# A change to a kernel

A Trainium2 kernel in Tile. Each change is traced through the code before it is run; then its result is given, and at the end why.

## The inputs

From the reference program:

~~~python
D_MODEL = 2048
BATCH = 1
SEQ = 256
DEPTH = 2
N_A_LAYERS = DEPTH // 2
N_B_LAYERS = DEPTH - N_A_LAYERS
CHUNK = 128
A_WIDTH = D_MODEL
A_GROUPS = 8
A_GROUP_DIM = A_WIDTH // A_GROUPS
HEAD_DIM = 64
N_Q_HEADS = D_MODEL // HEAD_DIM
N_KV_HEADS = 4
Q_PER_KV = N_Q_HEADS // N_KV_HEADS
WINDOW = 128
ROPE_THETA = 10000.0
D_FF = 4 * D_MODEL
LN_EPS = 1e-5
DEEPNORM_ALPHA = (2.0 * DEPTH) ** 0.25
DEEPNORM_BETA = (8.0 * DEPTH) ** -0.25
kernel_name = "yoco_sgu_swa_sink_deepnorm_trunk"
_drawn_inputs = setup_inputs
def setup_inputs(seed: int = 0) -> dict:
    key = jax.random.key(seed)
    ks = jax.random.split(key, 20)
    f32 = jnp.float32
    def nrm(k, shape, scale):
        return jax.random.normal(k, shape, f32) * scale
    x = jax.random.normal(ks[0], (BATCH, SEQ, D_MODEL), f32)
    a_w_in = nrm(ks[1], (N_A_LAYERS, D_MODEL, 2 * A_WIDTH), D_MODEL ** -0.5)
    a_b_in = nrm(ks[2], (N_A_LAYERS, 2 * A_WIDTH), 0.02)
    a_ln_v_g = 1.0 + nrm(ks[3], (N_A_LAYERS, A_WIDTH), 0.02)
    a_ln_v_b = nrm(ks[4], (N_A_LAYERS, A_WIDTH), 0.02)
    a_w_s = nrm(ks[5], (N_A_LAYERS, A_GROUPS, CHUNK, CHUNK), CHUNK ** -0.5)
    a_b_s = 1.0 + nrm(ks[6], (N_A_LAYERS, A_GROUPS, CHUNK), 0.1)
    a_w_out = nrm(ks[7], (N_A_LAYERS, A_WIDTH, D_MODEL), DEEPNORM_BETA * A_WIDTH ** -0.5)
    w_k = nrm(ks[8], (D_MODEL, N_KV_HEADS * HEAD_DIM), D_MODEL ** -0.5)
    w_v = nrm(ks[9], (D_MODEL, N_KV_HEADS * HEAD_DIM), DEEPNORM_BETA * D_MODEL ** -0.5)
    kv_w = jnp.concatenate([w_k, w_v], axis=-1)
    kv_b = nrm(ks[10], (2 * N_KV_HEADS * HEAD_DIM,), 0.02)
    b_w_q = nrm(ks[11], (N_B_LAYERS, D_MODEL, N_Q_HEADS * HEAD_DIM), D_MODEL ** -0.5)
    b_b_q = nrm(ks[12], (N_B_LAYERS, N_Q_HEADS * HEAD_DIM), 0.02)
    b_sinks = nrm(ks[13], (N_B_LAYERS, N_Q_HEADS), 1.0)
    b_w_o = nrm(ks[14], (N_B_LAYERS, N_Q_HEADS * HEAD_DIM, D_MODEL),
                DEEPNORM_BETA * (N_Q_HEADS * HEAD_DIM) ** -0.5)
    mlp_w_up = nrm(ks[15], (DEPTH, D_MODEL, D_FF), DEEPNORM_BETA * D_MODEL ** -0.5)
    mlp_w_down = nrm(ks[16], (DEPTH, D_FF, D_MODEL), DEEPNORM_BETA * D_FF ** -0.5)
    ln_g = 1.0 + nrm(ks[17], (DEPTH, 2, D_MODEL), 0.02)
    ln_b = nrm(ks[18], (DEPTH, 2, D_MODEL), 0.02)
    return {"x": x, "a_w_in": a_w_in, "a_b_in": a_b_in, "a_ln_v_g": a_ln_v_g,
            "a_ln_v_b": a_ln_v_b, "a_w_s": a_w_s, "a_b_s": a_b_s, "a_w_out": a_w_out,
            "kv_w": kv_w, "kv_b": kv_b, "b_w_q": b_w_q, "b_b_q": b_b_q,
            "b_sinks": b_sinks, "b_w_o": b_w_o, "mlp_w_up": mlp_w_up,
            "mlp_w_down": mlp_w_down, "ln_g": ln_g, "ln_b": ln_b}
def setup_inputs(seed=0):
    import zlib
    import numpy as np
    out = dict(_drawn_inputs(seed))
    spreads = {}
    factors = {'a_b_in': 8.0,
     'a_ln_v_g': 31.234,
     'a_ln_v_b': 31.882,
     'kv_b': 7.821,
     'b_b_q': 64.0,
     'b_sinks': 8.0,
     'a_b_s': 3.63,
     'b_w_q': 2.919}
    for name, (base, spread) in spreads.items():
        noise = np.random.default_rng([zlib.crc32(name.encode()), seed]).standard_normal(out[name].shape)
        drawn = base * np.exp(spread * noise) if base else spread * noise
        out[name] = __import__('jax').numpy.asarray(drawn.astype(out[name].dtype))
    for name, factor in factors.items():
        out[name] = (out[name] * factor).astype(out[name].dtype)
    return out
~~~

## The kernel

This version passes the check below.

~~~python
from contextlib import ExitStack
from functools import partial
import numpy as np
import concourse.bass as bass
import concourse.tile as tile
from concourse import mybir
from concourse._compat import with_exitstack
from concourse.masks import make_identity
F32 = mybir.dt.float32
F32R = mybir.dt.float32r
AF = mybir.ActivationFunctionType
ALU = mybir.AluOpType
AX = mybir.AxisListType
P = 128
S = 256
NT = S // P
D = 2048
NK = D // P
DFF = 4 * D
NFC = DFF // D
HD = 64
NQH = D // HD
NKV = 4
QPK = NQH // NKV
NG = 8
ALPHA = 4.0 ** 0.25
EPS = 1e-5
NEG = -3.0e38
TILE = 1024
RAW = 4
SLOTS = 5
EXTRA_SLOTS = 5
TAIL_LEAD = 6
TAIL_TURNS = (11, 12, 13, 13)
HEAD_LEAD = 4
HEAD_TURNS = (2, 3, 4, 5)
class Weights:
    def __init__(self, tc, pool, tiles):
        self.tc, self.nc, self.pool, self.tiles = tc, tc.nc, pool, tiles
        self.others = []
        self.borrowed, self.borrowed_from = [], 0
        self.raw, self.parts, self.held = {}, {}, []
        self.n_raw = self.n_split = self.n_used = 0
        self.free = {"w": SLOTS, "extra": 0}
        self.extra, self.extra_end = None, 0
        self.in_order = False
    def lend(self, pool, end):
        self.extra, self.extra_end = pool, end
        self.free["extra"] = EXTRA_SLOTS
    def borrow(self, tile, first):
        self.borrowed, self.borrowed_from = [(tile[:, i, 0], tile[:, i, 1]) for i in range(4)], first
    def _place(self, n):
        if n >= self.borrowed_from and self.borrowed:
            return "borrowed", *self.borrowed.pop(0)
        for kind, pool, bufs in (("extra", self.extra, EXTRA_SLOTS), ("w", self.pool, SLOTS)):
            left = self.extra_end - n
            if self.free[kind] and (0 < left <= EXTRA_SLOTS or left > 2 * EXTRA_SLOTS
                                    if kind == "extra" else not 0 < left <= EXTRA_SLOTS):
                self.free[kind] -= 1
                return kind, *(pool.tile([P, TILE], F32R, tag=f"w_{part}", bufs=bufs, name=f"w_{part}")
                               for part in ("hi", "lo"))
        return None
    def ahead(self, n_split=None):
        nc = self.nc
        n_split = len(self.tiles) if n_split is None else n_split
        while self.n_split < min(n_split, len(self.tiles)):
            place = self._place(self.n_split)
            if place is None:
                break
            kind, hi, lo = place
            self.load(self.n_split + 1)
            raw = self.raw.pop(self.n_split)
            for s in self.pieces(self.n_split):
                nc.scalar.copy(out=hi[:, s], in_=raw[:, s])
                sub = nc.vector.tensor_tensor(out=lo[:, s], in0=raw[:, s], in1=hi[:, s].bitcast(F32),
                                              op=ALU.subtract)
                if self.in_order:
                    self.tc.keep_in_program_order(sub)
            self.parts[self.n_split] = (hi, lo, kind)
            self.n_split += 1
    def pieces(self, n):
        return [slice(0, TILE // 2), slice(TILE // 2, TILE)] if n == 0 else [slice(0, TILE)]
    def load(self, n):
        while self.n_raw < min(n, len(self.tiles)):
            raw = self.pool.tile([P, TILE], F32, tag="w_raw", bufs=RAW, name="w_raw")
            for s in self.pieces(self.n_raw):
                self.dma(raw[:, s], self.tiles[self.n_raw][:, s])
            self.raw[self.n_raw] = raw
            self.n_raw += 1
            if self.others:
                self.dma(*self.others.pop(0))
    def dma(self, out, in_):
        self.tc.keep_in_program_order(self.nc.sync.dma_start(out=out, in_=in_))
    def get(self, ahead=None):
        n = self.n_used
        self.n_used += 1
        self.ahead(None if ahead is None else n + 1 + ahead)
        self.load(self.n_split + RAW)
        hi, lo, kind = self.parts.pop(n)
        self.held.append(kind)
        return hi, lo
    def release(self):
        kind = self.held.pop(0)
        if kind != "borrowed":
            self.free[kind] += 1
@with_exitstack
def trunk(ctx: ExitStack, tc: tile.TileContext, t, out):
    nc = tc.nc
    const = ctx.enter_context(tc.tile_pool(name="const", bufs=1))
    wpool = ctx.enter_context(tc.tile_pool(name="wpool", bufs=1))
    big = ctx.enter_context(tc.tile_pool(name="big", bufs=1))
    bc = ctx.enter_context(tc.tile_pool(name="bc", bufs=2))
    work = ctx.enter_context(tc.tile_pool(name="work", bufs=2))
    small = ctx.enter_context(tc.tile_pool(name="small", bufs=2))
    psum = ctx.enter_context(tc.tile_pool(name="psum", bufs=2, space=bass.MemoryType.PSUM))
    def tiles_of(name):
        w = t[name]
        return [w[i] for i in range(w.shape[0])]
    order = []
    ends = {}
    for name in ("win_v", "win_u", "wout", "mlp0", "kv", "wq", "wo", "mlp1"):
        order += (mlp_order(tiles_of("up" + name[3:]), tiles_of("down" + name[3:]))
                  if name.startswith("mlp") else tiles_of(name))
        ends[name] = len(order)
    weights = Weights(tc, wpool, order)
    ident = const.tile([P, P], F32, name="ident")
    make_identity(nc, ident)
    half = const.tile([P, 1], F32, name="half")
    nc.gpsimd.memset(half, -0.5)
    warm = const.tile([P, 1], F32, name="warm")
    nc.scalar.activation(out=warm, in_=half, func=AF.Gelu)
    zeros = work.tile([P, 512], F32, tag="part", name="zeros")
    nc.vector.memset(zeros, 0.0)
    for n in range(2):
        ps = psum.tile([P, 512], F32, tag="aux", name="ps_w")
        nc.tensor.matmul(out=ps, lhsT=zeros[:, 0:P], rhs=zeros, start=True, stop=True)
    def load_wide(name):
        c = bc.tile([P, D], F32, tag="wide", name=f"b_{name}")
        for s in (slice(0, D // 2), slice(D // 2, D)):
            weights.others.append((c[:, s], t[name][:, s].partition_broadcast(P)))
        return c
    def split(dst_hi, dst_lo, src):
        nc.scalar.copy(out=dst_hi, in_=src)
        nc.vector.tensor_tensor(out=dst_lo, in0=src, in1=dst_hi.bitcast(F32), op=ALU.subtract)
    def row_steps(stat, apart=False):
        if apart:
            ps = [psum.tile([P, 512], F32, tag="mm", name="ps_r") for tok in range(NT)]
        else:
            both = psum.tile([P, NT, 512], F32, tag="mm", name="ps_r")
            ps = [both[:, tok, :] for tok in range(NT)]
        def step(i, tok, hi, lo):
            for j in range(2):
                k = 2 * i + j
                wh, wl = hi[:, j * 512:(j + 1) * 512], lo[:, j * 512:(j + 1) * 512]
                xh = stat[:, k, tok * P:(tok + 1) * P]
                xl = stat[:, k, S + tok * P:S + (tok + 1) * P]
                first, last = k == 0, k == NK - 1
                nc.tensor.matmul(out=ps[tok], lhsT=xh, rhs=wh, start=first, stop=False)
                nc.tensor.matmul(out=ps[tok], lhsT=xh, rhs=wl, start=False, stop=False)
                nc.tensor.matmul(out=ps[tok], lhsT=xl, rhs=wh, start=False, stop=last)
        return ps, [partial(step, i) for i in range(NK // 2)]
    def rows_product(stat, fillers=None):
        ps, steps = row_steps(stat)
        for i, step in enumerate(steps):
            hi, lo = weights.get()
            for tok in range(NT):
                step(tok, hi, lo)
            weights.release()
            if fillers is not None:
                fillers(i)
        return ps
    def col_steps(stat):
        ps = psum.tile([P, 2, 2 * S], F32, tag="mm", name="ps_c")
        def step(i, tok, hi, lo):
            s = slice(0, S) if tok is None else slice(tok * P, (tok + 1) * P)
            def both(a):
                return a if tok is None else a.rearrange("p (h t) -> p h t", h=2)[:, :, s]
            for j in range(4):
                k = 4 * i + j
                for b in range(2):
                    w = slice(j * 256 + b * P, j * 256 + (b + 1) * P)
                    first, last = k == 0, k == NK - 1
                    def high():
                        nc.tensor.matmul(out=both(ps[:, b, :]), lhsT=hi[:, w], rhs=both(stat[:, k, :]),
                                         start=first, stop=last)
                    def low():
                        nc.tensor.matmul(out=ps[:, b, s], lhsT=lo[:, w], rhs=stat[:, k, s],
                                         start=False, stop=False)
                    for half in ((low, high) if last else (high, low)):
                        half()
        return ps, [partial(step, i) for i in range(NK // 4)]
    def cols_product(stat, fillers=None):
        ps, steps = col_steps(stat)
        for i, step in enumerate(steps):
            hi, lo = weights.get()
            step(None, hi, lo)
            weights.release()
            if fillers is not None:
                fillers(i)
        return ps
    turns = []
    def skewed(steps, lead, done=None, turn_at=()):
        held = []
        for i in range(len(steps) + lead):
            if i < len(steps):
                held.append(weights.get(1 if turns else None))
                steps[i](0, *held[-1])
                if i == len(steps) - 1 and done is not None:
                    done(0)
            if i >= lead:
                steps[i - lead](1, *held.pop(0))
                weights.release()
            for _ in range(turn_at.count(i)):
                turns.pop(0)()
        if done is not None:
            done(1)
    def gather_halves(ps, bias=None):
        part = work.tile([P, 2, S], F32, tag="part", name="part")
        if bias is None:
            nc.scalar.copy(out=part, in_=ps[:, :, S:])
        else:
            for b in range(2):
                nc.scalar.activation(out=part[:, b, :], in_=ps[:, b, S:], func=AF.Identity,
                                     bias=bias[:, b:b + 1])
        full = work.tile([P, 2, S], F32, tag="full", name="full")
        nc.vector.tensor_tensor(out=full, in0=ps[:, :, 0:S], in1=part, op=ALU.add)
        return full
    def stats_tile():
        return small.tile([P, NT, 4, 6], F32, tag="stats", name="stats")
    def moments(stats, tok):
        mv = small.tile([P, 2], F32, tag="mv", bufs=4, name="mv")
        nc.vector.bn_aggr(out=mv, in_=stats[:, tok])
        ve = small.tile([P, 1], F32, tag="ve", bufs=4, name="ve")
        nc.vector.tensor_scalar(out=ve, in0=mv[:, 1:2], scalar1=EPS, scalar2=None, op0=ALU.add)
        rstd = small.tile([P, 1], F32, tag="rstd", bufs=4, name="rstd")
        nc.gpsimd.tensor_tensor(out=rstd, in0=ve, in1=half, op=ALU.pow)
        return mv[:, 0:1], rstd
    def norm_rows(acc, stats, g, b, tok, done):
        mu, rstd = moments(stats, tok)
        shift = small.tile([P, 1], F32, tag="shift", bufs=4, name="shift")
        nc.vector.scalar_tensor_tensor(out=shift, in0=mu, scalar=-1.0, in1=rstd,
                                       op0=ALU.mult, op1=ALU.mult)
        for q in (3, 0, 1, 2):
            s = slice(q * 512, (q + 1) * 512)
            a = acc[:, tok, s]
            if q == 3:
                nc.scalar.activation(out=a, in_=a, func=AF.Identity, scale=rstd, bias=shift)
                nc.gpsimd.tensor_tensor(out=a, in0=a, in1=g[:, s], op=ALU.mult)
                nc.gpsimd.tensor_tensor(out=a, in0=a, in1=b[:, s], op=ALU.add)
            else:
                nc.vector.scalar_tensor_tensor(out=a, in0=a, scalar=mu, in1=g[:, s],
                                               op0=ALU.subtract, op1=ALU.mult)
                nc.vector.scalar_tensor_tensor(out=a, in0=a, scalar=rstd, in1=b[:, s],
                                               op0=ALU.mult, op1=ALU.add)
                done(q)
        done(3)
    def norm_transposed(acc, stats, g, b, xT, tok):
        def turn(q):
            pt = psum.tile([P, 4, P], F32, tag="aux", name="pt")
            for k in range(4):
                kk = slice((4 * q + k) * P, (4 * q + k + 1) * P)
                nc.tensor.transpose(out=pt[:, k, :], in_=acc[:, tok, kk], identity=ident)
            kk = slice(4 * q, 4 * q + 4)
            split(xT[:, kk, tok * P:(tok + 1) * P], xT[:, kk, S + tok * P:S + (tok + 1) * P], pt)
        norm_rows(acc, stats, g, b, tok, lambda q: turns.append(partial(turn, q)))
    def residual(acc, ps, n, stats, scale, toks=range(NT)):
        s = slice(n * 512, (n + 1) * 512)
        for tok in toks:
            nc.vector.scalar_tensor_tensor(out=acc[:, tok, s], in0=acc[:, tok, s], scalar=scale,
                                           in1=ps[tok], op0=ALU.mult, op1=ALU.add)
            if stats is not None:
                nc.vector.bn_stats(out=stats[:, tok, n, :], in_=acc[:, tok, s])
    def last_rows(x, stat, stats, scale, norm, norm_turns=True):
        ps, steps = row_steps(stat, apart=True)
        def done(tok):
            weights.in_order = True
            residual(x, ps, 3, stats, scale, [tok])
            norm(tok)
        skewed(steps, TAIL_LEAD, done, TAIL_TURNS if norm_turns else ())
    def borrow(tag, first):
        if first < len(order):
            weights.borrow(big.tile([P, 4, 2, TILE], F32R, tag=tag, name="lent"), first)
    def mlp(x, xT, norm, loads, tags, end):
        stats = stats_tile()
        x_tag, h_tag = tags
        for fc in range(NFC):
            def act(c, ps):
                full = gather_halves(ps)
                nc.vector.scalar_tensor_tensor(out=full, in0=full, scalar=0.0, in1=full,
                                               op0=ALU.max, op1=ALU.mult)
                split(hT[:, 2 * c:2 * c + 2, 0:S], hT[:, 2 * c:2 * c + 2, S:], full)
            c0 = 0
            if fc == 1:
                loads()
            if fc == 0:
                c0 = HEAD_LEAD // 4
                heads = [col_steps(xT) for _ in range(c0)]
                skewed([f for _, steps in heads for f in steps], HEAD_LEAD, turn_at=HEAD_TURNS)
            hT = big.tile([P, NK, 2 * S], F32R, tag=h_tag, name="hT")
            if fc == 0:
                for c in range(c0):
                    act(c, heads[c][0])
            for c in range(c0, NK // 2):
                act(c, cols_product(xT))
                if c == 2:
                    weights.in_order = False
            if fc == NFC - 1:
                borrow(x_tag, end)
            for n in range(4):
                st = stats if fc == NFC - 1 else None
                scale = ALPHA if fc == 0 else 1.0
                if n == 3 and fc == NFC - 1:
                    last_rows(x, hT, st, scale, partial(norm, stats, hT), end < len(order))
                else:
                    residual(x, rows_product(hT), n, st, scale)
    cos = const.tile([P, S], F32, name="cos")
    sin = const.tile([P, S], F32, name="sin")
    bk = const.tile([P, 2], F32, name="bk")
    bq = const.tile([P, NK], F32, name="bq")
    bvv = const.tile([P, NKV * HD], F32, name="bvv")
    sink = const.tile([P, NQH], F32, name="sink")
    mask = const.tile([P, 2 * P], F32, name="mask")
    nc.gpsimd.memset(mask, 0.0)
    nc.gpsimd.affine_select(out=mask, in_=mask, compare_op=ALU.is_gt, fill=NEG, base=0,
                            pattern=[[1, 2 * P]], channel_multiplier=-1)
    nc.gpsimd.affine_select(out=mask, in_=mask, compare_op=ALU.is_ge, fill=NEG, base=P,
                            pattern=[[-1, 2 * P]], channel_multiplier=1)
    x = big.tile([P, NT, D], F32, tag="xa", name="x")
    xT = big.tile([P, NK, 2 * S], F32R, tag="A", name="xT")
    with tc.tile_pool(name="gating", bufs=1) as gp:
        raw = gp.tile([P, NK, S], F32, tag="uT", name="raw")
        for q in range(8):
            for k in ([slice(0, 1), slice(1, 2)] if q == 0 else [slice(2 * q, 2 * q + 2)]):
                weights.dma(raw[:, k, :], t["xT"][:, k, :])
                if k.start == 0:
                    weights.load(1)
                split(xT[:, k, 0:S], xT[:, k, S:], raw[:, k, :])
            weights.ahead(q + 1)
            weights.load(q + 2)
        bv = gp.tile([P, NK, S], F32, tag="uT", name="bv").rearrange("p k s -> p (k s)")
        for n in range(4):
            s = slice(n * 512, (n + 1) * 512)
            weights.others.append((bv[:, s], t["b_in_v"][:, s].partition_broadcast(P)))
        bs = gp.tile([P, NG * P], F32, name="bs")
        wsT = gp.tile([P, NG, P], F32, name="wsT")
        lnv_g = bc.tile([P, D], F32, tag="wide", name="lnv_g")
        lnv_b = bc.tile([P, D], F32, tag="wide", name="lnv_b")
        bu = gp.tile([P, NK], F32, name="bu")
        weights.others.append((wsT, t["w_sT"]))
        for w, name in ((lnv_g, "lnv_g"), (lnv_b, "lnv_b")):
            for s in (slice(0, D // 2), slice(D // 2, D)):
                weights.others.append((w[:, s], t[name][:, s].partition_broadcast(P)))
        weights.others.append((bu, t["b_in_u"]))
        weights.others.append((bs, t["b_s"].partition_broadcast(P)))
        for b in range(NT):
            for s in (slice(0, D // 2), slice(D // 2, D)):
                weights.others.append((x[:, b, s], t["x"][b * P:(b + 1) * P, s]))
        weights.others += [(cos, t["cos"]), (sin, t["sin"]), (bk, t["b_k"]), (bq, t["b_q"]),
                           (bvv, t["b_v"].partition_broadcast(P)),
                           (sink, t["sinks"].partition_broadcast(P))]
        v = gp.tile([P, NT, D], F32, name="v")
        vstats = stats_tile()
        for n in range(4):
            ps = rows_product(xT)
            if n == 1:
                nc.gpsimd.affine_select(out=wsT, in_=wsT, compare_op=ALU.is_ge, fill=0.0, base=0,
                                        pattern=[[0, NG], [1, P]], channel_multiplier=-1)
            s = slice(n * 512, (n + 1) * 512)
            for tok in range(NT):
                tmp = work.tile([P, 512], F32, tag="part", name="tmp")
                nc.vector.tensor_tensor(out=tmp, in0=ps[tok], in1=bv[:, s], op=ALU.add)
                nc.scalar.activation(out=v[:, tok, s], in_=tmp, func=AF.Gelu)
                nc.vector.bn_stats(out=vstats[:, tok, n, :], in_=v[:, tok, s])
        def norm_v():
            for tok in range(NT):
                mu, rstd = moments(vstats, tok)
                for q in range(4):
                    s = slice(q * 512, (q + 1) * 512)
                    nc.vector.scalar_tensor_tensor(out=v[:, tok, s], in0=v[:, tok, s], scalar=mu,
                                                   in1=lnv_g[:, s], op0=ALU.subtract, op1=ALU.mult)
                    nc.vector.scalar_tensor_tensor(out=v[:, tok, s], in0=v[:, tok, s], scalar=rstd,
                                                   in1=lnv_b[:, s], op0=ALU.mult, op1=ALU.add)
        uT = gp.tile([P, NK, S], F32, tag="uT", name="uT")
        yT = big.tile([P, NK, 2 * S], F32R, tag="B", name="yT")
        def gate(g):
            ps = psum.tile([P, 2, NT, P], F32, tag="aux", name="ps_g")
            for b in range(2):
                for c in range(NT):
                    d = (2 * g + b) * P
                    nc.tensor.matmul(out=ps[:, b, c, :], lhsT=v[:, c, d:d + P], rhs=wsT[:, g, :],
                                     start=True, stop=True)
            sg = work.tile([P, 2 * NT, P], F32, tag="part", name="sg")
            nc.vector.tensor_tensor(
                out=sg, in0=ps.rearrange("p b c i -> p (b c) i"),
                in1=bs[:, g * P:(g + 1) * P].unsqueeze(1).to_broadcast([P, 2 * NT, P]), op=ALU.add)
            y = work.tile([P, 2, S], F32, tag="full", name="y")
            nc.vector.tensor_tensor(out=y, in0=sg.rearrange("p (b c) i -> p b (c i)", b=2),
                                    in1=uT[:, 2 * g:2 * g + 2, :], op=ALU.mult)
            split(yT[:, 2 * g:2 * g + 2, 0:S], yT[:, 2 * g:2 * g + 2, S:], y)
        for c in range(NK // 2):
            ps = cols_product(xT)
            full = gather_halves(ps)
            for b in range(2):
                kk = 2 * c + b
                nc.scalar.activation(out=uT[:, kk, :], in_=full[:, b, :], func=AF.Gelu,
                                     bias=bu[:, kk:kk + 1])
            if c == 0:
                norm_v()
            if c >= 2:
                gate(c - 2)
        gate(6)
        gate(7)
    stats = stats_tile()
    g0, b0 = load_wide("ln_g00"), load_wide("ln_b00")
    with tc.tile_pool(name="extra0", bufs=1) as extra:
        weights.lend(extra, ends["mlp0"])
        borrow("A", ends["wout"])
        for n in range(3):
            residual(x, rows_product(yT), n, stats, ALPHA)
        last_rows(x, yT, stats, ALPHA, lambda tok: norm_transposed(x, stats, g0, b0, yT, tok))
        kept = []
        def norm(stats, hT, tok):
            kept[2:] = [hT]
            norm_transposed(x, stats, *kept, tok)
        mlp(x, yT, norm, lambda: kept.extend((load_wide("ln_g01"), load_wide("ln_b01"))),
            ("B", "A"), ends["mlp0"])
        xT = kept[2]
    with tc.tile_pool(name="attn", bufs=2) as attn:
        def rope(ps, bias, out_, scale):
            full = gather_halves(ps, bias)
            swap = attn.tile([P, 2, S], F32, tag="swap", name="swap")
            for q in range(4):
                src, dst = slice((q ^ 1) * 32, (q ^ 1) * 32 + 32), slice(q * 32, q * 32 + 32)
                if q % 2:
                    nc.scalar.copy(out=swap[dst], in_=full[src])
                else:
                    nc.vector.tensor_copy(out=swap[dst], in_=full[src])
            both = [P, 2, S]
            for a, table in ((full, cos), (swap, sin)):
                nc.vector.scalar_tensor_tensor(out=a, in0=a, scalar=scale,
                                               in1=table.unsqueeze(1).to_broadcast(both),
                                               op0=ALU.mult, op1=ALU.mult)
            nc.vector.tensor_tensor(out=out_, in0=full, in1=swap, op=ALU.add)
        kr = attn.tile([P, 2, S], F32, bufs=1, name="kr")
        psk, steps = col_steps(xT)
        psv = psum.tile([P, NT, 512], F32, tag="mm", name="ps_v")
        def v_step(i, tok, hi, lo):
            for j in range(4):
                k = 4 * i + j
                wh, wl = hi[:, j * 256:(j + 1) * 256], lo[:, j * 256:(j + 1) * 256]
                o = psv[:, tok, 0:256]
                xh = xT[:, k, tok * P:(tok + 1) * P]
                xl = xT[:, k, S + tok * P:S + (tok + 1) * P]
                first, last = k == 0, k == NK - 1
                nc.tensor.matmul(out=o, lhsT=xh, rhs=wh, start=first, stop=False)
                nc.tensor.matmul(out=o, lhsT=xh, rhs=wl, start=False, stop=False)
                nc.tensor.matmul(out=o, lhsT=xl, rhs=wh, start=False, stop=last)
        skewed(steps, 4, turn_at=HEAD_TURNS)
        for i in range(NK // 4):
            hi, lo = weights.get()
            for tok in range(NT):
                v_step(i, tok, hi, lo)
            weights.release()
        weights.in_order = False
        rope(psk, bk, kr, 1.0)
        kT = attn.tile([P, NKV, S], F32, bufs=1, name="kT")
        for g in range(NKV):
            src = kr[(g % 2) * HD:(g % 2 + 1) * HD, g // 2, :]
            nc.vector.tensor_copy(out=kT[0:HD, g, :], in_=src)
            nc.scalar.copy(out=kT[HD:P, g, :], in_=src)
        vv = attn.tile([P, NT, NKV * HD], F32, bufs=1, name="vv")
        nc.vector.tensor_tensor(out=vv, in0=psv[:, :, 0:256],
                                in1=bvv.unsqueeze(1).to_broadcast([P, NT, NKV * HD]), op=ALU.add)
        oT = big.tile([P, NK, 2 * S], F32R, tag="B", name="oT")
        def attention(g, qT):
            units = [(0, 0, 8, 1), (1, 0, 4, 2), (1, 4, 4, 2)]
            st = {}
            def scores(u):
                n, h0, nh, nb = units[u]
                sc = psum.tile([P, 1024], F32, tag="aux", name="sc")
                w = nb * P
                for h in range(h0, h0 + nh):
                    r = slice((h % 2) * HD, (h % 2 + 1) * HD)
                    i = (h % 2) * (nh // 2) + (h - h0) // 2
                    nc.tensor.matmul(out=sc[:, i * w:(i + 1) * w],
                                     lhsT=qT[r, h // 2, n * P:(n + 1) * P], rhs=kT[r, g, 0:w],
                                     start=True, stop=True)
                p = attn.tile([P, nh, w], F32, tag="p", name="p")
                m = mask[:, 2 * P - w:].unsqueeze(1).to_broadcast([P, nh, w])
                nc.vector.tensor_tensor(out=p, in0=sc.rearrange("p (h k) -> p h k", h=nh), in1=m,
                                        op=ALU.add)
                sk = sink[:, g * QPK + h0:g * QPK + h0 + nh].rearrange("p (j r) -> p r j", r=2)
                top = small.tile([P, nh], F32, tag="top", bufs=3, name="top")
                nc.vector.reduce_max(out=top, in_=p, axis=AX.X)
                top2 = top.rearrange("p (r j) -> p r j", r=2)
                nc.vector.tensor_tensor(out=top2, in0=top2, in1=sk, op=ALU.max)
                es = small.tile([P, nh], F32, tag="es", bufs=3, name="es")
                nc.vector.tensor_tensor(out=es.rearrange("p (r j) -> p r j", r=2), in0=sk, in1=top2,
                                        op=ALU.subtract)
                nc.vector.tensor_scalar(out=top, in0=top, scalar1=-1.0, scalar2=None, op0=ALU.mult)
                den = small.tile([P, nh], F32, tag="den", bufs=3, name="den")
                for i in range(nh):
                    nc.scalar.activation(out=p[:, i, :], in_=p[:, i, :], func=AF.Exp,
                                         bias=top[:, i:i + 1], accum_out=den[:, i:i + 1])
                nc.scalar.activation(out=es, in_=es, func=AF.Exp)
                rinv = small.tile([P, nh], F32, tag="rinv", bufs=3, name="rinv")
                nc.vector.tensor_tensor(out=rinv, in0=den, in1=es, op=ALU.add)
                nc.vector.reciprocal(out=rinv, in_=rinv)
                st["p", u], st["rinv", u] = p, rinv
            def flip(u):
                n, h0, nh, nb = units[u]
                p = st["p", u]
                ps = psum.tile([P, 8, P], F32, tag="aux", name="ps_p")
                for i in range(nh):
                    for b in range(nb):
                        nc.tensor.transpose(out=ps[:, i * nb + b, :], in_=p[:, i, b * P:(b + 1) * P],
                                            identity=ident)
                pT = attn.tile([P, 8, P], F32, tag="pT", name="pT")
                nc.scalar.copy(out=pT[:, 0:4, :], in_=ps[:, 0:4, :])
                nc.vector.tensor_copy(out=pT[:, 4:8, :], in_=ps[:, 4:8, :])
                st["pT", u] = pT
            def values(u):
                n, h0, nh, nb = units[u]
                pT = st["pT", u]
                if h0 == 0:
                    st["o", n] = attn.tile([P, QPK, HD], F32, tag="o", name="o")
                ps = psum.tile([P, nh, HD], F32, tag="aux", name="ps_o")
                for h in range(nh):
                    i = (h % 2) * (nh // 2) + h // 2
                    for b in range(nb):
                        nc.tensor.matmul(out=ps[:, h, :], lhsT=pT[:, i * nb + b, :],
                                         rhs=vv[:, b, g * HD:(g + 1) * HD],
                                         start=b == 0, stop=b == nb - 1)
                r = st["rinv", u].rearrange("p (r j) -> p j r", r=2)
                nc.vector.tensor_tensor(
                    out=st["o", n][:, h0:h0 + nh, :].rearrange("p (j r) d -> p j r d", r=2),
                    in0=ps.rearrange("p (j r) d -> p j r d", r=2),
                    in1=r.unsqueeze(3).to_broadcast([P, nh // 2, 2, HD]), op=ALU.mult)
            def turn(n):
                ps = psum.tile([P, 4, P], F32, tag="aux", name="ps_t")
                o = st["o", n].rearrange("p h d -> p (h d)")
                for b in range(4):
                    nc.tensor.transpose(out=ps[:, b, :], in_=o[:, b * P:(b + 1) * P], identity=ident)
                s = slice(n * P, (n + 1) * P)
                split(oT[:, 4 * g:4 * g + 4, s], oT[:, 4 * g:4 * g + 4, S + n * P:S + (n + 1) * P], ps)
            return [lambda: scores(0), lambda: scores(1), lambda: flip(0), lambda: scores(2),
                    lambda: values(0), lambda: flip(1), lambda: turn(0), lambda: values(1),
                    lambda: flip(2), lambda: values(2), lambda: turn(1)]
        g0, b0 = load_wide("ln_g10"), load_wide("ln_b10")
        steps = []
        def do_step(_):
            for _ in range(2):
                if steps:
                    steps.pop(0)()
        for g in range(NKV):
            qT = attn.tile([P, 4, S], F32, tag="qT", name="qT")
            for c in range(2):
                ps = cols_product(xT, do_step)
                rope(ps, bq[:, 4 * g + 2 * c:4 * g + 2 * c + 2], qT[:, 2 * c:2 * c + 2, :], HD ** -0.5)
            while steps:
                steps.pop(0)()
            steps = attention(g, qT)
        stats = stats_tile()
        residual(x, rows_product(oT, do_step), 0, stats, ALPHA)
    extra = ctx.enter_context(tc.tile_pool(name="extra1", bufs=1))
    weights.lend(extra, ends["mlp1"])
    borrow("A", ends["wo"])
    for n in range(1, 3):
        residual(x, rows_product(oT), n, stats, ALPHA)
    last_rows(x, oT, stats, ALPHA, lambda tok: norm_transposed(x, stats, g0, b0, oT, tok))
    wide = []
    def norm_out(stats, hT, tok):
        def store(q):
            s = slice(q * 512, (q + 1) * 512)
            nc.sync.dma_start(out=out[tok * P:(tok + 1) * P, s], in_=x[:, tok, s])
        norm_rows(x, stats, *wide, tok, store)
    mlp(x, oT, norm_out, lambda: wide.extend((load_wide("ln_g11"), load_wide("ln_b11"))),
        ("B", "A"), ends["mlp1"])
def mlp_order(up, down):
    n_up, n_down = len(up) // NFC, len(down) // NFC
    order = []
    for fc in range(NFC):
        order += up[fc * n_up:(fc + 1) * n_up] + down[fc * n_down:(fc + 1) * n_down]
    return order
def row_tiles(w):
    k, n = w.shape
    return w.reshape(k // 256, 2, P, n // 512, 512).transpose(3, 0, 2, 1, 4).reshape(-1, P, TILE)
def col_tiles(w):
    k, n = w.shape
    return w.reshape(k // 512, 4, P, n // 256, 256).transpose(3, 0, 2, 1, 4).reshape(-1, P, TILE)
def by_partition(v):
    return v.reshape(-1, P).T
def tables():
    f32 = np.float32
    freq = f32(10000.0) ** (-np.arange(0, HD, 2, dtype=f32) / f32(HD))
    ang = np.arange(S, dtype=f32)[:, None] * freq[None, :]
    cos, sin = np.cos(ang).T, np.sin(ang).T
    return np.concatenate([cos] * 4).astype(f32), np.concatenate([-sin, sin] * 2).astype(f32)
def layout(i):
    a = {k: np.asarray(v) for k, v in i.items()}
    x = a["x"][0]
    d = {"x": x, "xT": x.reshape(S, NK, P).transpose(2, 1, 0)}
    d["win_v"], d["win_u"] = row_tiles(a["a_w_in"][0][:, D:]), col_tiles(a["a_w_in"][0][:, :D])
    d["wout"] = row_tiles(a["a_w_out"][0])
    kv, kb = a["kv_w"], NKV * HD
    d["kv"] = np.concatenate([col_tiles(kv[:, :kb]), col_tiles(kv[:, kb:])])
    d["wq"], d["wo"] = col_tiles(a["b_w_q"][0]), row_tiles(a["b_w_o"][0])
    for l in range(2):
        d[f"up{l}"] = col_tiles(a["mlp_w_up"][l])
        d[f"down{l}"] = np.concatenate(
            [row_tiles(a["mlp_w_down"][l][fc * D:(fc + 1) * D]) for fc in range(NFC)])
    d["b_in_v"], d["b_in_u"] = a["a_b_in"][:, D:], by_partition(a["a_b_in"][0, :D])
    d["lnv_g"], d["lnv_b"] = a["a_ln_v_g"], a["a_ln_v_b"]
    d["b_s"] = a["a_b_s"].reshape(1, NG * P)
    d["w_sT"] = a["a_w_s"][0].transpose(2, 0, 1)
    g, b = a["ln_g"], a["ln_b"]
    for l in range(2):
        for s in range(2):
            d[f"ln_g{l}{s}"], d[f"ln_b{l}{s}"] = g[l, s][None], b[l, s][None]
    d["cos"], d["sin"] = tables()
    d["b_k"], d["b_v"] = by_partition(a["kv_b"][:kb]), a["kv_b"][None, kb:]
    d["b_q"] = by_partition(a["b_b_q"][0])
    d["sinks"] = a["b_sinks"]
    return {k: np.ascontiguousarray(v) for k, v in d.items()}
def kernel(**inputs):
    import concourse.bacc as bacc
    from concourse.bass_utils import run_bass_kernel_spmd
    arrays = layout(inputs)
    nc = bacc.Bacc("TRN2", target_bir_lowering=False, num_devices=1)
    t = {k: nc.dram_tensor(f"in_{k}", v.shape, mybir.dt.from_np(v.dtype), kind="ExternalInput").ap()
         for k, v in arrays.items()}
    out = nc.dram_tensor("out", (S, D), F32, kind="ExternalOutput").ap()
    with tile.TileContext(nc) as tc:
        trunk(tc, t, out)
    r = run_bass_kernel_spmd(nc, [{f"in_{k}": v for k, v in arrays.items()}], core_ids=[0])
    return r.results[0]["out"].reshape(1, S, D)
~~~

## The check

Each version is built for the chip and then run in the instruction-level simulator with its race detector on. The run must end, and the outputs must be finite and agree with the reference within bounds. A version can fail by a data race, a semaphore race, a deadlock, NaN or inf, wrong values, a read of memory that it has not written, or a refusal by the build. The simulator fills memory that was never written with NaN and refuses most reads of bytes that still belong to an earlier tile. Tile gives a tile its slot at its first write; tiles of one tag take their slots in the order in which the code first writes them, while other ready work may be reordered; a deadlock over slots is found when the kernel is built. The race detector takes semaphore waits and drains, with what follows from them, as order. Queue order serves between TensorE's matmuls and transposes, except in the row-tile case below; on another engine it does not order a compute instruction's write after an earlier compute instruction's read, whatever the distance. It also counts as data races, when nothing orders them, two engines on one PSUM bank and 32-partition quadrant, reads included; two matmuls from different row tiles of one tiling mode into one bank and quadrant; and two Pool instructions in which different Q7 cores both read or both write the same 16 partitions, the cores being counted from each operand's start partition. A wait on an engine's compute instruction covers its earlier compute instructions. Most reads of SBUF or PSUM bytes last written under another tensor's name are refused, padding included.

## Change 1, to the kernel above

~~~diff
--- before.py
+++ after.py
@@ -426,9 +426,9 @@
             ("B", "A"), ends["mlp0"])
         xT = kept[2]
     with tc.tile_pool(name="attn", bufs=2) as attn:
-        def rope(ps, bias, out_, scale):
+        def rope(ps, bias, scale):
             full = gather_halves(ps, bias)
-            swap = attn.tile([P, 2, S], F32, tag="swap", name="swap")
+            swap = attn.tile([P, 2, S], F32, tag="swap", bufs=1, name="swap")
             for q in range(4):
                 src, dst = slice((q ^ 1) * 32, (q ^ 1) * 32 + 32), slice(q * 32, q * 32 + 32)
                 if q % 2:
@@ -440,8 +440,8 @@
                 nc.vector.scalar_tensor_tensor(out=a, in0=a, scalar=scale,
                                                in1=table.unsqueeze(1).to_broadcast(both),
                                                op0=ALU.mult, op1=ALU.mult)
-            nc.vector.tensor_tensor(out=out_, in0=full, in1=swap, op=ALU.add)
-        kr = attn.tile([P, 2, S], F32, bufs=1, name="kr")
+            nc.vector.tensor_tensor(out=full, in0=full, in1=swap, op=ALU.add)
+            return full
         psk, steps = col_steps(xT)
         psv = psum.tile([P, NT, 512], F32, tag="mm", name="ps_v")
         def v_step(i, tok, hi, lo):
@@ -462,12 +462,16 @@
                 v_step(i, tok, hi, lo)
             weights.release()
         weights.in_order = False
-        rope(psk, bk, kr, 1.0)
-        kT = attn.tile([P, NKV, S], F32, bufs=1, name="kT")
-        for g in range(NKV):
-            src = kr[(g % 2) * HD:(g % 2 + 1) * HD, g // 2, :]
-            nc.vector.tensor_copy(out=kT[0:HD, g, :], in_=src)
-            nc.scalar.copy(out=kT[HD:P, g, :], in_=src)
+        kr = rope(psk, bk, 1.0)
+        kT = attn.tile([P, 2, NKV, S], F32R, bufs=1, name="kT")
+        for h in range(2):
+            src = kr[h * HD:(h + 1) * HD]
+            for other in range(2):
+                r = slice(other * HD, (other + 1) * HD)
+                nc.scalar.copy(out=kT[r, 0, h::2, :], in_=src)
+                nc.vector.tensor_tensor(out=kT[r, 1, h::2, :], in0=src,
+                                        in1=kT[h * HD:(h + 1) * HD, 0, h::2, :].bitcast(F32),
+                                        op=ALU.subtract)
         vv = attn.tile([P, NT, NKV * HD], F32, bufs=1, name="vv")
         nc.vector.tensor_tensor(out=vv, in0=psv[:, :, 0:256],
                                 in1=bvv.unsqueeze(1).to_broadcast([P, NT, NKV * HD]), op=ALU.add)
@@ -480,11 +484,11 @@
                 sc = psum.tile([P, 1024], F32, tag="aux", name="sc")
                 w = nb * P
                 for h in range(h0, h0 + nh):
-                    r = slice((h % 2) * HD, (h % 2 + 1) * HD)
                     i = (h % 2) * (nh // 2) + (h - h0) // 2
-                    nc.tensor.matmul(out=sc[:, i * w:(i + 1) * w],
-                                     lhsT=qT[r, h // 2, n * P:(n + 1) * P], rhs=kT[r, g, 0:w],
-                                     start=True, stop=True)
+                    for part in range(2):
+                        nc.tensor.matmul(out=sc[:, i * w:(i + 1) * w],
+                                         lhsT=qT[:, h, n * P:(n + 1) * P], rhs=kT[:, part, g, 0:w],
+                                         start=part == 0, stop=part == 1)
                 p = attn.tile([P, nh, w], F32, tag="p", name="p")
                 m = mask[:, 2 * P - w:].unsqueeze(1).to_broadcast([P, nh, w])
                 nc.vector.tensor_tensor(out=p, in0=sc.rearrange("p (h k) -> p h k", h=nh), in1=m,
@@ -553,10 +557,16 @@
                 if steps:
                     steps.pop(0)()
         for g in range(NKV):
-            qT = attn.tile([P, 4, S], F32, tag="qT", name="qT")
+            qT = attn.tile([P, QPK, S], F32R, tag="qT", bufs=1, name="qT")
             for c in range(2):
                 ps = cols_product(xT, do_step)
-                rope(ps, bq[:, 4 * g + 2 * c:4 * g + 2 * c + 2], qT[:, 2 * c:2 * c + 2, :], HD ** -0.5)
+                q = rope(ps, bq[:, 4 * g + 2 * c:4 * g + 2 * c + 2], HD ** -0.5)
+                for h in range(2):
+                    heads = slice(4 * c + h, 4 * c + 4, 2)
+                    r, other = (slice(i * HD, (i + 1) * HD) for i in (h, 1 - h))
+                    nc.scalar.copy(out=qT[r, heads, :], in_=q[r])
+                    nc.vector.tensor_tensor(out=qT[other, heads, :], in0=q[r],
+                                            in1=qT[r, heads, :].bitcast(F32), op=ALU.subtract)
             while steps:
                 steps.pop(0)()
             steps = attention(g, qT)
~~~

### Trace

1. The diff, hunk by hunk.
   - `rope` loses `out_`; tag `swap` drops to `bufs=1`; the sum lands in `full` (work pool, 2 slots), which is returned.
   - The `kr` tile goes; `kr` now names the `full` tile returned by `rope(psk, bk, 1.0)`.
   - `kT` becomes `[P, 2, NKV, S]` F32R, holding hi and lo parts, filled by loops over `h` and `other`.
   - `scores` issues two matmuls per head, over 128 partitions, into the same columns of `sc`.
   - `qT` becomes `[P, QPK, S]` F32R with `bufs=1`, filled by a copy and a subtract per `c` and `h`.

2. Space in the `attn` pool, per partition. Before: swap 4, kr 2, kT 4, vv 2, p 8, pT 8, o 4, qT 8, which is 40 KiB. After: swap 2, kT 2·4·256·4 = 8 KiB, vv 2, p 8, pT 8, o 4, qT 8·256·4 = 8 KiB, again 40 KiB. Nothing grows.

3. `rope` writing in place: `out=full, in0=full, in1=swap` is element-aligned, same addresses in and out, with fp32 throughout. `swap` at one slot: the next `rope` writes it only after the previous sum has read it, and no holder of `swap` outlives its `rope`. `full` has two slots; `kr` is read only by the kT loop, and each `q` only by the loop right after its `rope`, before the next `gather_halves`. No slot cycle forms.

4. Does `kr` have the right shape for `src`? `src = kr[h * HD:(h + 1) * HD]` is `[64, 2, 256]`, and `kT[r, 0, h::2, :]` picks g = h and h+2, also `[64, 2, 256]`. The old mapping was `kr[(g % 2) * HD..., g // 2]`; g = h gives row block h, index 0, and g = h+2 gives index 1. The mapping agrees.

5. Running the kT loop by hand, with hi meaning index 0 and lo index 1.
   - h=0, other=0: the copy writes hi on partitions 0:64, heads 0 and 2. The subtract reads `in1=kT[h * HD:(h + 1) * HD, 0, h::2, :]`, that is hi on 0:64, heads 0 and 2. These bytes were just written on ScalarE, and Tile makes the wait.
   - h=0, other=1: the copy writes hi on 64:128, heads 0 and 2. The subtract reads hi on 0:64 again, written on the previous trip, and writes lo on 64:128.
   - h=1, other=0: the copy writes hi on 0:64, heads 1 and 3, because `r` is `slice(0, 64)`. The subtract reads hi on 64:128, heads 1 and 3.
   - h=1, other=1: the copy writes hi on 64:128, heads 1 and 3. The subtract reads that.

6. Who has written hi on 64:128, heads 1 and 3, when the third trip's subtract reads it? The first trip wrote 0:64; the second wrote 64:128 but for heads 0 and 2 only (`h::2` with h=0); the third trip's copy wrote 0:64. The only writer is the fourth trip's copy, later in program order. Tile tracks a read against earlier writers, so the later copy becomes a write after a read and is made to wait for the subtract. Reordering therefore cannot rescue the read.

7. What lies in those bytes? `kT` is a `bufs=1` tile allocated once, so no earlier kT exists. The `attn` pool opens after `gating` (about 40 KiB: uT 16, v 16, bs 4, wsT 4) and `extra0` (5 slots of two 4 KiB tiles, 40 KiB) have closed, so it most plausibly reuses their space, whose last writes carry other tensors' names. Such a read is refused. Were the bytes never written, they would hold NaN, and the read would still be of unwritten memory. Exact placement is not printed, but both cases start with the same illegal read.

8. Are the operands of that subtract otherwise legal? in0 is `kr[64:128]` and in1 `kT[64:128]`, so both SBUF inputs start in the same quadrant, as the Trainium skill asks of two-input Vector instructions. The output at partition 0 differs, as the former kT copies already did between halves. The bitcast to F32 keeps the 4-byte size. The build has no visible ground to refuse it.

9. `qT` fill: for h=1, `r` is 64:128 and `other` 0:64. The copy writes `qT[r, heads]` first and the subtract reads `qT[r, heads]`, the same bytes. `heads = slice(4c + h, 4c + 4, 2)` gives 4c+1 and 4c+3, two heads, matching `q[r]` of `[64, 2, 256]`. Each head thus has hi in one half and lo in the other, both written before `scores`. Here the order is sound, unlike in kT.

10. `qT` with one slot: group g+1 writes it first after `cols_product` of c=0, whose four fillers issue eight steps. The three `scores` steps sit at positions 0, 1 and 3 of the list, so every reader of the old qT is already in the code before the new write. No deadlock.

11. `scores`: K is 128 rows, holding q hi and q lo; part 0 multiplies k hi, part 1 adds k lo, with `start=part == 0`. The two matmuls of one head are adjacent, so no other group's start clears the bits between them; column groups of a bank are otherwise complete. Output widths 128 or 256 stay inside one 512-column bank. All tiles are full-height, so the earlier two-row-tile arrangement is gone.

12. Weighing: slots, shapes, PSUM and the q path close. The kT loop at h=1, other=0 reads hi data that only the next trip writes, on every schedule, before any attention score exists. Any NaN or wrong value would follow from it. The forecast is a refused read of memory not yet written under kT's name.

Verdict before the run: it reads memory that it has not written, or goes out of bounds (chance of passing: 3 in 100).

### Result

The version read memory that it had not written, or went out of bounds.

~~~text
RuntimeError: Attempt to read data for sbuf tensor kT_8266 (id: 1251) accessed memory that's potentially conflicting with
  - w_hi_7707 (line 60, id: 1196)
  - w_hi_7725 (line 60, id: 1205)
~~~

## Trying a fix

Step 6 found this fault. The refused read of `kT_8266` is the third trip's subtract; `w_hi_7707` and `w_hi_7725` are weight tiles whose bytes lie under the unwritten hi rows, as step 7 expected of `extra0`. The half that `in1` names must be filled first.

~~~diff
--- before.py
+++ after.py
@@ -467,5 +467,5 @@
         for h in range(2):
             src = kr[h * HD:(h + 1) * HD]
-            for other in range(2):
+            for other in (h, 1 - h):
                 r = slice(other * HD, (other + 1) * HD)
                 nc.scalar.copy(out=kT[r, 0, h::2, :], in_=src)
~~~

For each `h` the first trip now copies hi into the half that both subtracts read, so every `in1` byte has an earlier writer. For `h` = 0 the order is unchanged. All four trips still run, so kT is filled whole; tiles, slots and the 40 KiB total stay. The attention part has not yet run in this form, so a hidden fault in the qT fill or the scores is the remaining risk, though their shapes and order check out. Chance of passing: 93 in 100.

The patched version passed the check.

The run confirms that filling the source's half first ends the refused read; the patched version was not run on a chip. It cures the fault: each subtract now follows a copy into the bytes that it reads. It gives up no part of the change, and nothing else in the loop moves. The `qT` fill already copies before it subtracts, so the code shows no other place to mend.

## Why change 1 failed

The deciding rule comes from the check: most reads of bytes last written under another tensor's name are refused. Before the change the `kT` loop only copied from `kr` and never read `kT`, so the order of the halves did not matter.

By the code, a chip would be harmed too: the low part of heads 1 and 3 on partitions 0:64 would come from leftover data, and `scores` uses it.

The trace in hindsight. Steps 5 and 6 decided it, and they hold. Step 5 ran all four trips by hand, and step 6 listed every writer of the high part on 64:128, heads 1 and 3.

Recounted: the `attn` pool holds 40 KiB per partition before and after, as step 2 says; eight filler steps in the `cols_product` of c=0 for group g+1 and `scores` at positions 0, 1 and 3 of the list, from step 10, also hold.

Step 7 left two cases open, since addresses are not printed. The message settles that the bytes last belonged to other tensors, so they were not merely unwritten. The patched version's pass supports the conclusions of steps 9 to 11 in the simulator alone.

To carry over. When a split reads back its own rounded high part while a loop writes copies of it to several partition halves, run every trip and check that the half read has been written before that read, in that trip or an earlier one.
